# A change to a kernel

A Trainium2 kernel in raw Bass. Each change is traced through the code before it is run; then its result is given, and at the end why.

## The inputs

From the reference program:

~~~python
D_MODEL = 2048
BATCH = 1
SEQ = 256
DEPTH = 1
CHUNK = 64
GDN_HEAD_DIM = 128
GDN_WIDTH = D_MODEL // 2
GDN_HEADS = GDN_WIDTH // GDN_HEAD_DIM
SC_WIDTH = D_MODEL - GDN_WIDTH
GDN_CONV = 4
SC_CONV = 3
FFN_CONV = 3
N_MEM = 256
XATTN_HEADS = 4
XATTN_HEAD_DIM = D_MODEL // XATTN_HEADS
D_FF = ((8 * D_MODEL // 3 + 255) // 256) * 256
N_MIX_IN = 4 * GDN_WIDTH + 2 * GDN_HEADS + 3 * SC_WIDTH
EPS = 1e-6
Q_BLOCK = 128
HEAD_WIDTH = 128
MLA_HEADS = (D_MODEL // 2) // HEAD_WIDTH
MLA_NOPE_DIM = 128
MLA_ROPE_DIM = 64
MLA_V_DIM = 128
MLA_QK_DIM = MLA_NOPE_DIM + MLA_ROPE_DIM
MLA_Q_RANK = 768
MLA_KV_RANK = 512
MLA_WIDTH = MLA_HEADS * MLA_V_DIM
FOX_HEADS = (D_MODEL // 2) // HEAD_WIDTH
FOX_HEAD_DIM = HEAD_WIDTH
FOX_WIDTH = FOX_HEADS * FOX_HEAD_DIM
D_MIX = MLA_WIDTH + FOX_WIDTH
ROPE_THETA = 10000.0
NORM_EPS = 1e-6
IN_SPLITS = (MLA_Q_RANK, MLA_KV_RANK, MLA_ROPE_DIM, MLA_WIDTH,
             FOX_WIDTH, FOX_WIDTH, FOX_WIDTH, FOX_HEADS, FOX_WIDTH)
def setup_inputs(seed=0):
    out = dict(first_inputs(seed))
    for name, value in second_inputs(seed + 1).items():
        if name != "x":
            out[name + "_2"] = value
    return out
def setup_inputs(seed=0):
    import zlib
    import numpy as np
    out = dict(_drawn_inputs(seed))
    spreads = {}
    factors = {'gdn_out_norm': 7.736,
     'xattn_norm': 8.0,
     'mem_norm': 8.0,
     'ffn_norm': 4.529,
     'g_q_latent_2': 8.0,
     'g_kv_latent_2': 6.037,
     'g_post_2': 30.931,
     'b_forget_2': 64.0}
    for name, (base, spread) in spreads.items():
        noise = np.random.default_rng([zlib.crc32(name.encode()), seed]).standard_normal(out[name].shape)
        drawn = base * np.exp(spread * noise) if base else spread * noise
        out[name] = __import__('jax').numpy.asarray(drawn.astype(out[name].dtype))
    for name, factor in factors.items():
        out[name] = (out[name] * factor).astype(out[name].dtype)
    return out
~~~

## The kernel

This version passes the check below. Parts that the changes do not touch are left out, as marked.

~~~python
import concourse.bass as bass
from concourse import mybir
from contextlib import ExitStack
import numpy as np
F32 = mybir.dt.float32
F32R = mybir.dt.float32r
I32 = mybir.dt.int32
ALU = mybir.AluOpType
ACT = mybir.ActivationFunctionType
AX = mybir.AxisListType
P = 128
S = 256
# ... lines 13 to 32 left out
UNIT0, CHUNK0 = {}, {}
_u = _b = 0
for _name, _n, _k in STREAM:
    UNIT0[_name], CHUNK0[_name] = _u, _b // BLK
# ... lines 37 to 46 left out
N_COLS = _at
CST, _at = {}, 0
# ... lines 49 to 51 left out
    CST[_name] = _at
    _at += _n
N_CST = _at
# ... lines 55 to 59 left out
NORM, SQ0, TN0, _s, _t = {}, {}, {}, 0, 0
for _i, (_name, _n) in enumerate((("mem", 8), ("mix", 8), ("xa", 8), ("ffn", 8), ("pre", 8),
                                  ("gq", 3), ("gkv", 2), ("post", 8))):
# ... lines 63 to 69 stand in the diff
RK_COL = 96
def sl(start, n):
    return slice(start, start + n) if isinstance(start, int) else bass.ds(start, n)
def build_program(nc, wst, xT, memT, cols_d, cst_d, pos_d, out_d):
    ctx = ExitStack()
    with ctx:
# ... lines 76 to 85 left out
        qkv = at("qkv", 128, [24, S])
        y = at("y", 160, [KT, S])
        cst = at("cst", 176, [N_CST])
        cols = at("cols", 183.75, [N_COLS])
        tn = at("tn", 186, [4, S])
        acc = at("acc", 190, [2, S])
        sq = at("sq", 192, [2, S])
        rr = at("rr", 194, [S])
        cy = at("cy", 195, [2, S])
        cz = at("cz", 197, [2, S])
        cw = at("cw", 199, [2, S])
        cv = at("cv", 201, [2, S])
# ... lines 98 to 102 left out
        inv, invT, lv = at("inv", 90, [4, P]), at("invT", 92, [4, P]), at("lv", 94, [4, P])
        vs, zs, vb = at("vs", 152, [2, S]), at("zs", 154, [2, S]), at("vb", 156, [4, P])
        kd, qd = at("kd", 158, [2, P]), at("qd", 159, [2, P])
# ... lines 106 to 116 left out
        qnope, qrope = at("qnope", 128, [8, S]), at("qrope", 136, [4, S])
# ... lines 118 to 124 left out
        acc2 = at("acc2", 195, [2, S])
        qmask = at("qmask", 195, [2, S])
# ... lines 127 to 130 left out
        ident = cst[:, CST["ident"]:CST["ident"] + P]
        epsq = cst[:, CST["epsq"]:CST["epsq"] + P]
        ones = cst[:, CST["ones"]:CST["ones"] + P]
# ... lines 134 to 136 left out
        def c1(name, parts=slice(0, P)):
            return cst[parts, CST[name]:CST[name] + 1]
        def col(name, i=0, parts=slice(0, P)):
            return cols[parts, sl(COLS[name] + i, 1)]
        bank = [ctx.enter_context(nc.psum_tensor(f"unit{i}", [P, 2, S], F32)) for i in range(2)]
        pb = [ctx.enter_context(nc.psum_tensor(f"pb{i}", [P, 2, S], F32)) for i in range(6)]
        pb4 = [b[:, :, :].rearrange("p a (b c) -> p (a b) c", b=2) for b in pb]
        sems = {}
        def sem(name):
            if name not in sems:
                sems[name] = ctx.enter_context(nc.semaphore(name))
            return sems[name]
        raw_ready = [sem(f"raw_ready{i}") for i in range(SLOTS)]
        hi_ready, lo_ready, w_used = sem("hi_ready"), sem("lo_ready"), sem("w_used")
        evacuated = sem("evacuated")
        h_ready = sem("h_ready")
        def smc(c, n=1):
            return sm[:, sl(c, n)]
        def loop(eng, n, body, first=False):
            if first:
                body(0)
            with eng.Fori(1 if first else 0, n) as it:
                body(it)
# ... lines 160 to 165 stand in the diff
            with sp.Fori(1, N_CHUNKS // SLOTS) as it:
                for s in range(SLOTS):
                    sp.wait_ge(lo_ready, SLOTS * it + (s - SLOTS + 1))
                    sp.dma_start(raw[:, s], wst[SLOTS * it + s]).then_inc(raw_ready[s], 16)
            for c in range(N_CHUNKS // SLOTS * SLOTS, N_CHUNKS):
# ... lines 171 to 187 stand in the diff
                nc.gpsimd.tensor_tensor(acc[:, :, :], src(0), src(0), ALU.mult).then_inc(done, 1)
                with pool.Fori(1, nt) as j:
# ... lines 190 to 197 left out
            with_mem = sem("squares")
# ... lines 199 to 211 left out
            def k_squares(u):
# ... lines 213 to 216 left out
                nc.gpsimd.tensor_copy(sq[:, :, :], qkv[:, sl(2 * u + 8, 2), :]).then_inc(ks, 1)
# ... lines 218 to 242 left out
            ps = sem("pre_squares")
            def gains(name, j):
                return cols[:, sl(COLS[name] + 2 * j, 2)].unsqueeze(2).to_broadcast([P, 2, S])
            def pre_squares(j):
                first = isinstance(j, int)
# ... lines 248 to 261 left out
                pool.wait_ge(ps, k + 1)
                step(to[:, :, :], to[:, :, :], to[:, :, :], ALU.mult)
                pool.wait_ge(ps, k + 2)
                if not first:
                    step(acc2[:, :, :], acc2[:, :, :], sq[:, :, :], ALU.add)
                    pool.wait_ge(ps, 5 * j + 3)
# ... lines 268 to 271 left out
            sum_squares("gq", pair(lat), lambda j: pool.wait_ge(evacuated, j + (UNIT0["lat"] + 1)), nt=3)
            pool.wait_ge(sem("rms_ready"), NORM["gq"])
            sum_squares("gkv", pair(lat, 6), lambda j: pool.wait_ge(evacuated, j + (UNIT0["lat"] + 4)), nt=2)
            def mla_pair(it):
                pool.wait_ge(evacuated, UNIT0["ukv"] + 8)
                if not isinstance(it, int):
                    pool.wait_ge(sem("ca_pv"), 2 * it - 1)
                nc.gpsimd.tensor_copy(qpair[:, :, :], qnope[:, sl(2 * it, 2)]).then_inc(sem("qpair_ready"), 1)
                nc.gpsimd.tensor_copy(vpair[:, :, :], vm[:, :, sl(256 * it, 256)]).then_inc(sem("vpair_ready"), 1)
            loop(pool, 4, mla_pair, first=True)
            ro, done = sem("post_scaled"), sem("squares")
            def post(j):
                first = isinstance(j, int)
                s0 = SQ0["post"]
                pool.wait_ge(evacuated, j + (UNIT0["out"] + 1))
                yp = pair(y)(j)
                nc.gpsimd.tensor_tensor((acc if first else sq)[:, :, :], yp, yp, ALU.mult).then_inc(done, 1)
                if not first:
                    pool.wait_ge(done, 2 * j + s0)
# ... lines 291 to 300 stand in the diff
                pool.wait_ge(sem("out_pool"), 2 * n + 1)
                nc.gpsimd.tensor_tensor(xp, xp, yp, ALU.add).then_inc(sem("out_pool"), 1)
        @block.tensor
        def _(pe):
            def mm(out, lhsT, rhs, start=True, stop=True):
                return nc.tensor.matmul(out, lhsT, rhs, start=start, stop=stop, skip_group_check=True)
            def turn(out, in_, idn):
                return nc.tensor.transpose(out, in_, idn)
            def unit(name, it, n, j, K=KT, tokens=False, src=None, hwait=None, step=None,
# ... lines 310 to 313 left out
                if isinstance(it, int):
                    blk0 += it * n * K
                    if UNIT0[name] + n * it + j >= 2:
                        pe.wait_ge(evacuated, UNIT0[name] + n * it + j - 1)
                else:
                    pe.wait_ge(evacuated, n * it + (u - 1))
                per = 0 if isinstance(it, int) else n * K // BLK
                for k in range(K):
# ... lines 322 to 328 left out
                    if hwait is not None:
                        pe.wait_ge(h_ready, hwait + k + 1)
                    if gwait is not None and k % 2 == 0:
# ... lines 332 to 351 left out
                    if step is not None and sub % 2 == 1:
                        step(K // BLK * 2 * j + k // 2)
            def token_sums(a, out):
                for t in range(2):
                    for i in range(2):
# ... lines 357 to 362 stand in the diff
                mm(pb[5][:, 0, :], ones, acc[:, 0, :], True, False)
                last = mm(pb[5][:, 0, :], ones, acc[:, 1, :], False, True)
                if columns:
                    last = token_sums(acc, pb[5][:, 1, 0:2])
                last.then_inc(sem("norm_sum"), 1)
            def gdn(g, it):
                if g == 1:
# ... lines 370 to 373 left out
                    for b in range(4):
                        kb, qb = (t[:, b // 2, (b % 2) * P:(b % 2 + 1) * P] for t in (kn, qn))
                        last = mm(pb4[1][:, b], kb, qb)
                    last.then_inc(sem("grams"), 1)
                elif g == 2:
                    pe.wait_ge(sem("head_rows"), 4 * it + 4)
# ... lines 380 to 396 stand in the diff
                    if l == 0:
                        pe.wait_ge(sem("inv0_copied"), it + 1)
# ... lines 399 to 418 left out
                elif g == 17:
                    pe.wait_ge(sem("new_copied"), 2 * it + 1)
                    pe.wait_ge(sem("kd_ready"), it + 1)
# ... lines 422 to 469 left out
            def ca(a, kind, it):
                def n(k):
                    return 2 * k * it + (k if kind == "mla" else 0)
                if a == 0:
                    if kind == "fox":
                        pe.wait_ge(sem("forget_rows"), 2 * it)
# ... lines 476 to 479 left out
                    else:
                        pe.wait_ge(sem("mla_q_masked"), 2 * it + 2)
# ... lines 482 to 496 left out
                else:
# ... lines 498 to 500 left out
                    v = fv if kind == "fox" else vpair
                    for i in range(2):
                        for m in range(2):
# ... lines 504 to 510 stand in the diff
                    norm_sum(norm, columns=columns)
                unit(name, 0, 2, 1, **kw)
                with pe.Fori(1, count // 2) as it:
# ... lines 514 to 542 left out
            pe.wait_ge(sem("k_norm"), 1)
# ... lines 544 to 590 left out
            last.then_inc(sem("norm_sum"), 1)
# ... lines 592 to 612 left out
            def fox(it):
# ... lines 614 to 618 left out
                for j in range(4):
                    unit("fox", it, 4, j, tokens=j == 3, step=step)
            fox(0)
            with pe.Fori(1, 4) as it:
                fox(it)
# ... lines 624 to 631 stand in the diff
                return nc.scalar.activation(out, in_, func, bias=bias, scale=scale, **kw)
            def split(c, per=0, it=0):
                if isinstance(it, int):
# ... lines 635 to 641 left out
                A(w_hi[:, s], raw[:, s], ACT.Copy).then_inc(hi_ready, 1)
            def units(name, it, n, evac=None, react=None, K=KT, after=None):
                m = n * K // BLK
                for j in range(n):
                    for i in range(K // BLK):
                        if react is not None:
                            react(j, i)
                        if i == K // BLK - 1 and evac is not None:
                            evac(j)
                        split(CHUNK0[name] + j * K // BLK + i + SLOTS, m, it)
                    if after is not None:
                        after(j)
            def done(name, it, n, j, K=KT):
                act.wait_ge(w_used, n * K // BLK * it + (CHUNK0[name] + (j + 1) * K // BLK))
            def norm_rms(name, width, out=rr, column=None):
                act.wait_ge(sem("norm_sum"), NORM[name])
# ... lines 658 to 673 left out
            def phase(name, count, n=2, evac=None, first=None, last=None, K=KT, after=None):
# ... lines 675 to 692 left out
                if up_ > lo_:
                    with act.Fori(lo_, up_) as it:
                        units(name, it, n, ev(it), K=K, after=af(it))
                if last is not None:
                    units(name, its - 1, n, ev(its - 1), re, K=K)
# ... lines 698 to 708 stand in the diff
            norm_rms("mix", D)
            act.wait_ge(evacuated, UNIT0["ba"] + 1)
            r = rows
            A(r[0:8, 2], r[0:8, 1], ACT.Abs, bias=col("dtb", 0, slice(0, 8))).then_inc(sem("ba_act"), 1)
            A(r[32:40, 0], r[32:40, 1], ACT.Sigmoid).then_inc(sem("ba_act"), 1)
            A(sm[0:8, EA_COL:EA_COL + 1], col("alog", 0, slice(0, 8)), ACT.Exp).then_inc(sem("ba_act"), 1)
            act.wait_ge(sem("ba_act"), 1)
            A(r[0:8, 2], r[0:8, 2], ACT.Exp, scale=-1.0).then_inc(sem("ba_act"), 1)
            split(CHUNK0["ba"] + SLOTS + 1)
# ... lines 718 to 726 stand in the diff
                    for t in range(2):
                        A(c[:, t], b[:, t], ACT.Copy, scale=col("gconv", 24 * 3 + (4 * it + (2 * j + t))))\
                            .then_inc(sem("qkv_tap0"), 1)
# ... lines 730 to 736 stand in the diff
                act.wait_ge(sem("k_summed"), 4)
                A(smc(RK_COL, 16), pb[3][:, 0, 0:16], ACT.Sqrt, bias=c1("eps")).then_inc(sem("k_rms"), 1)
            qkv_body(5, k_norm)
            act.wait_ge(sem("k_rows"), 1)
            A(rows[32:40, 1], pb[2][0:8, 0, :], ACT.Copy).then_inc(sem("k_rows_copied"), 1)
            act.wait_ge(sem("ba_dve"), 7)
            A(smc(EG_COL, 8), smc(G_COL + 8, 8), ACT.Exp).then_inc(sem("ba_act"), 1)
            def gdn(g, it):
                if g == 2:
                    act.wait_ge(sem("dec_args"), 6 * it + 6)
                    A(dec[:, :, :], dec[:, :, :], ACT.Exp).then_inc(sem("dec_ready"), 1)
# ... lines 748 to 760 stand in the diff
                elif g in (16, 19):
                    n = (g - 16) // 3
                    act.wait_ge(sem(f"new{n}"), it + 1)
                    A(vn[:, :, :].rearrange("p (i n) c -> p n i c", n=2)[:, n], pb4[3 * n][:, 0:2], ACT.Copy)\
                        .then_inc(sem("new_copied"), 1)
                elif g == 17:
                    act.wait_ge(sem("state"), it + 1)
                    A(s1[:, :, :], pb4[1][:, 0:2], ACT.Copy).then_inc(sem("state_copied"), 1)
# ... lines 769 to 775 left out
            def gdn_unit(it, fills=False):
                def react(j, i):
                    for s in (8 * j + 2 * i, 8 * j + 2 * i + 1):
                        if s in GDN_SLOT:
                            gdn(GDN_SLOT[s], it)
                    if fills and j == 3 and i > 0:
                        fill_y(i - 1)
                def evac(j):
# ... lines 784 to 805 stand in the diff
            def xa(a, h):
                if a == 0:
                    act.wait_ge(sem("xa_nmax"), 2 * h + 2)
                    for t in range(2):
                        A(pr[:, t], pb[0][:, t], ACT.Exp, bias=smc(NMAX + t), scale=XSC,
                          accum_out=smc(RSUM + t)).then_inc(sem("xa_exp"), 1)
                elif a == 1:
                    act.wait_ge(sem("xa_turned"), h + 1)
                    A(pT[:, 0:2], pb[1][:, :, :], ACT.Copy).then_inc(sem("xa_prob_copied"), 1)
            units("xq", 0, 2, lambda j: norm_rms("xa", D) if j == 0 else None)
            def xq_react(it):
                def react(j, i):
                    if (j, i) == (0, 0):
                        xa(0, it - 1)
                    elif (j, i) == (0, 2):
                        xa(1, it - 1)
                    elif isinstance(it, int) and j == 1 and i > 0:
                        fill_o(i - 1)
# ... lines 824 to 835 left out
            for s, nt in enumerate(SEGS):
                name = f"up{s}"
                g0 = sum(SEGS[:s]) // 2
                def evac(it, j):
# ... lines 840 to 845 left out
                def after(it, j):
                    act.wait_ge(evacuated, 2 * it + (UNIT0[name] + j + 1))
                    if j == 0:
                        A(cz[:, :], cy[:, :], ACT.Silu).then_inc(sem("gate_ready"), 1)
                    else:
                        act.wait_ge(sem("gated"), it + (g0 + 1))
                        A(g_hi[:, sl(2 * it, 2)], cv[:, :], ACT.Copy).then_inc(sem("g_hi_ready"), 1)
# ... lines 853 to 860 left out
                act.wait_ge(sem("norm_sum"), NORM["pre"])
# ... lines 862 to 869 left out
            def lat_react(it):
                def react(j, i):
                    if (it, j, i) == (1, 0, 2):
                        act.wait_ge(sem("rope_dve"), 8)
                        A(qm[:, :], sinr[:, :], ACT.Abs).then_inc(sem("rope_act"), 1)
                        A(sinr[:, :], sinr[:, :], ACT.Sin).then_inc(sem("rope_act"), 1)
                        act.wait_ge(sem("rope_act"), 1)
                        A(cosr[:, :], qm[:, :], ACT.Sin, bias=c1("hpi"), scale=-1.0).then_inc(sem("rope_act"), 1)
                    elif (it, j, i) == (2, 0, 1):
                        fill_latent("gq", 0, 4)
                    elif (it, j, i) == (2, 0, 2):
                        fill_latent("gq", 4, 6)
                    elif (it, j, i) == (2, 1, 1):
                        fill_latent("gkv", 0, 4, 6)
# ... lines 884 to 906 left out
            def ca(a, kind, it):
# ... lines 908 to 914 left out
                elif a == 1:
                    act.wait_ge(sem("ca_turned"), n(1))
                    A(pT2[:, 0:2], pb[3][:, :, :], ACT.Copy).then_inc(sem("ca_prob_copied"), 1)
            def fox_react(it, fox=True, mla=True):
                def react(j, i):
                    q = 4 * j + i
                    if q in CA_FOX and fox:
                        ca(CA_FOX[q], "fox", it)
                    elif q in CA_MLA and mla:
                        ca(CA_MLA[q], "mla", it)
                    elif not mla and j == 3 and i > 0:
                        fill_o2(i - 1)
                return react
            def fox_evac(it):
                def evac(j):
                    if j == 2:
                        act.wait_ge(evacuated, 4 * it + (UNIT0["fox"] + 3))
# ... lines 932 to 936 left out
            def gm_evac(j):
                act.wait_ge(evacuated, UNIT0["gm"] + j + 1)
                A(gg[:, j % 2], gg[:, j % 2], ACT.Silu).then_inc(sem("gate2_ready"), 1)
            def fill_o2(g):
                if g < 2:
                    act.wait_ge(sem("ca_o"), 8)
                else:
                    act.wait_ge(sem("o_gated"), 2 * g - 2)
                fill("o2", CHUNK0["out"], g, y)
# ... lines 946 to 951 stand in the diff
            V = nc.vector
            def tt(out, a, b, op):
                return V.tensor_tensor(out, a, b, op)
            def split(c, per=0, it=0):
                if isinstance(it, int):
# ... lines 957 to 962 left out
            def units(name, it, n, evac=None, react=None, K=KT, after=None):
                m = n * K // BLK
                for j in range(n):
                    for i in range(K // BLK):
                        if react is not None:
                            react(j, i)
                        if i == K // BLK - 1:
                            evac(j)
                        split(CHUNK0[name] + j * K // BLK + i + SLOTS, m, it)
                    if after is not None:
                        after(j)
# ... lines 974 to 976 left out
            def copy_to(name, it, n, j, out, K=KT):
                b = done(name, it, n, j, K)
                V.tensor_copy(out, b[:, :, :]).then_inc(evacuated, 1)
# ... lines 980 to 1043 left out
            def taps(name, b, acc_, wcol, n, base, shifted=None):
                for q in range(2 * n):
                    tap, t = q // 2, q % 2
                    if tap:
                        dve.wait_ge(sem(name), base + (q - 1))
                    V.scalar_tensor_tensor(acc_[:, t, tap + 1:], b[:, t, :S - tap - 1], wcol(tap, t),
                                           acc_[:, t, tap + 1:], ALU.mult, ALU.add)\
                        .then_inc(*((evacuated, 1) if q == 2 * n - 1 and shifted is None else (sem(name), 1)))
            dve.wait_ge(sem("cols_in"), 16)
# ... lines 1053 to 1056 left out
            phase("xk", 8, lambda it, j: scale_to("xk", it, 2, j, kx[:, sl(4 * it + 2 * j, 2)]),
                  first=lambda: rsqrt("mem", column=R_COL))
# ... lines 1059 to 1068 left out
            tt(r[:, 1], bank[UNIT0["ba"] % 2][:, 0], rr[:, :], ALU.mult).then_inc(evacuated, 1)
# ... lines 1070 to 1086 left out
            def qkv_evac(it):
                def evac(j):
                    b = scale_bank("qkv", it, 2, j)
                    dve.wait_ge(sem("qkv_tap0"), 4 * it + (2 * j + 2))
                    taps("qkv_taps", b, (cy, cz)[j],
                         lambda tap, t: col("gconv", 24 * (2 - tap) + (4 * it + (2 * j + t))), 3, 10 * it + 5 * j)
                return evac
            with dve.Fori(0, 4) as it:
                units("qkv", it, 2, qkv_evac(it))
# ... lines 1096 to 1105 stand in the diff
            dve.wait_ge(b_dve, 8)
            V.scalar_tensor_tensor(smc(NBEG_COL, 8), smc(B_COL + 8, 8), -1.0, smc(EG_COL, 8),
                                   ALU.mult, ALU.mult).then_inc(b_dve, 1)
            dve.wait_ge(b_dve, 9)
            dve.wait_ge(sem("k_norm"), 2)
            tt(smc(NBEG_COL, 8), smc(NBEG_COL, 8), smc(RK_COL + 8, 8), ALU.mult).then_inc(b_dve, 1)
            dve.wait_ge(b_dve, 10)
            def lev(l):
# ... lines 1114 to 1127 stand in the diff
                        V.tensor_scalar(dec[:, b], pb4[2][:, b], smc(G_COL + (b % 2) * 8 + b // 2 + 2 * it), 0.0,
                                        ALU.subtract, ALU.min).then_inc(sem("dec_args"), 1)
                    for i in range(2):
                        tt(smc(KD_ARG + i), pb4[2][:, 2 * i, P - 1:P], smc(G_COL + i + 2 * it), ALU.subtract)\
# ... lines 1132 to 1140 left out
                    tt(aT[:, :, :], aT[:, :, :], pb4[3], ALU.mult).then_inc(sem("a_steps"), 1)
# ... lines 1142 to 1144 left out
                    tt(invT[:, :, :], ident.unsqueeze(1).to_broadcast([P, 4, P]), lv[:, :, :], ALU.subtract)\
                        .then_inc(sem("inv0_ready"), 1)
                    dve.wait_ge(sem("inv0_ready"), it + 1)
# ... lines 1148 to 1153 left out
                    dve.wait_ge(sem("att_ready"), 3 * it + 1)
                    tt(attT[:, :, :], attT[:, :, :], causT.unsqueeze(1).to_broadcast([P, 4, P]), ALU.mult)\
# ... lines 1156 to 1169 stand in the diff
                elif 5 <= g < 16:
                    l = (g - 5) // 2
                    dve.wait_ge(sem("level_update"), 6 * it + (l + 1))
                    if l < 5:
                        tt(inv[:, :, :], inv[:, :, :], pb4[2], ALU.subtract).then_inc(sem("inv_updated"), 1)
                    tt(invT[:, :, :], invT[:, :, :], pb4[3], ALU.subtract).then_inc(sem("inv_updated"), 1)
# ... lines 1176 to 1180 left out
                elif g == 21:
                    dve.wait_ge(sem("out_rms"), it + 1)
                    V.reciprocal(osq[:, :, :], osq[:, :, :]).then_inc(sem("out_rsqrt"), 1)
# ... lines 1184 to 1190 left out
            def gdn_unit(it, fills=False):
                def react(j, i):
                    for s in (8 * j + 2 * i, 8 * j + 2 * i + 1):
                        if s in GDN_SLOT:
                            gdn(GDN_SLOT[s], it)
                    if fills and j == 3 and i > 0:
                        fill_y("y", i - 1)
                def evac(j):
                    if j < 3:
                        scale_to("gdn", it, 4, j, (zs, cy, cz)[j][:, :])
                        return
                    cs = sem("sc_scaled")
                    dve.wait_ge(evacuated, 4 * it + (UNIT0["gdn"] + 3))
                    tt(cz[:, :], cz[:, :], both(rr), ALU.mult).then_inc(cs, 1)
# ... lines 1205 to 1222 stand in the diff
            XSC = 512 ** -0.5
            def xa(a, h):
                if a == 0:
                    dve.wait_ge(sem("xa_scores"), h + 1)
                    V.tensor_reduce(smc(NMAX, 2), pb[0][:, :, :], AX.X, ALU.max, negate=True).then_inc(sem("xa_nmax"), 1)
                    dve.wait_ge(sem("xa_nmax"), 2 * h + 1)
                    V.tensor_scalar(smc(NMAX, 2), smc(NMAX, 2), XSC, None, ALU.mult).then_inc(sem("xa_nmax"), 1)
                    dve.wait_ge(sem("xa_exp"), 2 * h + 2)
                    V.reciprocal(smc(RINV, 2), smc(RSUM, 2)).then_inc(sem("xa_rinv"), 1)
                    dve.wait_ge(sem("xa_rinv"), h + 1)
                    for t in range(2):
                        V.tensor_scalar(pr[:, t], pr[:, t], smc(RINV + t), None, ALU.mult).then_inc(sem("xa_prob"), 1)
                elif a == 2:
                    dve.wait_ge(sem("xa_pv"), h + 1)
                    for q in range(2):
                        V.tensor_copy(y[:, sl(4 * h + 2 * q, 2)], pb[2 + q][:, :, :]).then_inc(sem("xa_o"), 1)
# ... lines 1239 to 1243 left out
            def xq_react(it):
                def react(j, i):
                    if (j, i) == (0, 0):
                        xa(0, it - 1)
                    elif (j, i) == (1, 0):
                        xa(2, it - 1)
                    elif isinstance(it, int) and j == 1:
                        fill_y("o", i - 1)
# ... lines 1252 to 1260 left out
            for s, nt in enumerate(SEGS):
                name = f"up{s}"
                g0 = sum(SEGS[:s]) // 2
                def evac(it, j):
# ... lines 1265 to 1273 left out
                def after(it, j):
                    if j == 1:
                        dve.wait_ge(sem("g_hi_ready"), it + (g0 + 1))
                        gt = sl(2 * it, 2)
                        tt(g_lo[:, gt], cv[:, :], g_hi[:, gt].bitcast(F32), ALU.subtract)\
                            .then_inc(sem("g_ready"), 1)
# ... lines 1280 to 1321 left out
            def lat_react(it):
                def react(j, i):
                    if (it, j, i) == (0, 1, 2):
                        rope_angles()
                    elif it == 1:
                        if j == 0:
                            for k in range(4 * i, 4 * i + 4):
                                V.scalar_tensor_tensor(x[:, k], x[:, k], col("fin", k), rf[:, :], ALU.mult,
                                                       ALU.mult).then_inc(sem("x_final"), 1)
                        elif i == 0:
                            dve.wait_ge(sem("rope_act"), 3)
                            V.tensor_scalar(sinr[:, :], sinr[:, :], c1("sgn"), None, ALU.mult).then_inc(rd, 1)
                    elif (it, j) == (2, 0) and i in (1, 2):
                        dve.wait_ge(evacuated, UNIT0["lat"] + 3)
                        fill_scaled("gq", 4 * i - 4, min(4 * i, 6), lat, "gq", lh_hi, lh_lo)
                    elif (it, j, i) == (2, 1, 1):
                        dve.wait_ge(evacuated, UNIT0["lat"] + 5)
                        fill_scaled("gkv", 0, 4, lat[:, 6:10], "gkv", lh_hi, lh_lo, 6)
# ... lines 1340 to 1346 left out
            def rope_key():
                dve.wait_ge(rd, 9)
                dve.wait_ge(evacuated, UNIT0["lat"] + 6)
# ... lines 1350 to 1361 left out
            def forget_rest():
# ... lines 1363 to 1366 left out
                V.tensor_tensor_scan(r[0:8, 0, 0:P], ones[0:8, :], r[0:8, 3, 0:P], 0.0, ALU.mult, ALU.add).then_inc(fd, 1)
# ... lines 1368 to 1370 left out
                V.tensor_tensor_scan(r[0:8, 0, P:S], ones[0:8, :], r[0:8, 3, P:S], sm[0:8, EA_COL:EA_COL + 1],
                                     ALU.mult, ALU.add).then_inc(fd, 1)
# ... lines 1373 to 1387 stand in the diff
                                V.tensor_scalar(db[:, 2 * i + t], pb[2][:, i],
                                                smc(C_COL + 8 * t + i - 2 + 2 * it), -1.0,
# ... lines 1390 to 1393 left out
                        for i in range(2):
                            dve.wait_ge(cd, 10 * it + (i - 3))
                            V.scalar_tensor_tensor(db[:, 2 * i:2 * i + 2], pb[i][:, :, :], P ** -0.5,
# ... lines 1397 to 1405 stand in the diff
                                                   cmask, ALU.mult, ALU.add).then_inc(cd, 1)
                        dve.wait_ge(cd, 10 * it + 2)
                    V.tensor_reduce(smc(NMAX, 4), db[:, :, :], AX.X, ALU.max, negate=True).then_inc(sem("ca_nmax"), 1)
                    dve.wait_ge(sem("ca_exp"), n(4))
                    V.reciprocal(smc(RINV, 4), smc(RSUM, 4)).then_inc(sem("ca_rinv"), 1)
# ... lines 1411 to 1417 left out
                else:
                    dve.wait_ge(sem("ca_pv"), n(1))
                    if fox:
                        dve.wait_ge(sem("fg_ready"), it)
                        tt(y[:, sl(2 * it - 2, 2)], pb[5][:, :, :], fg[:, :], ALU.mult).then_inc(sem("ca_o"), 1)
                    else:
                        V.tensor_copy(y[:, sl(2 * it + 8, 2)], pb[5][:, :, :]).then_inc(sem("ca_o"), 1)
            rsqrt("gq", out=rq)
            def uq_evac(u):
                if u % 2:
                    dve.wait_ge(w_used, CHUNK0["uq"] + 6 * (u + 1) // BLK)
                else:
                    dve.wait_ge(sem("mid_chunk"), u // 2 + 1)
                to = qnope[:, 2 * u:2 * u + 2] if u < 4 else lat[:, 2 * u - 8:2 * u - 6]
                tt(to, bank[(UNIT0["uq"] + u) % 2][:, :, :], both(rq), ALU.mult).then_inc(evacuated, 1)
# ... lines 1433 to 1445 left out
            for u in range(8):
                if u in (2, 4):
                    for p in range(u - 2, u):
                        tt(qrope[:, p], lat[:, p], cosr[:, :], ALU.mult).then_inc(qd_, 1)
# ... lines 1450 to 1452 left out
                        tt(qrope[:, p], qrope[:, p], tn[:, p], ALU.add).then_inc(qd_, 1)
# ... lines 1454 to 1464 left out
            def fox_react(it, fox=True, mla=True):
                def react(j, i):
                    q = 4 * j + i
                    if q in CA_FOX and fox:
                        ca(CA_FOX[q], "fox", it)
                    elif q in CA_MLA and mla:
                        ca(CA_MLA[q], "mla", it)
                    elif not mla and j == 3 and i > 0:
                        fill_y("o2", i - 1)
                return react
            def fox_evac(it):
                def evac(j):
# ... lines 1477 to 1489 left out
                yy = y[:, 8 + 2 * j:10 + 2 * j]
                tt(yy, yy, gg[:, j % 2], ALU.mult).then_inc(sem("o_gated"), 1)
# ... lines 1492 to 1501 stand in the diff
                if j:
                    dve.wait_ge(od, j)
                    xp = x[:, 2 * j - 2:2 * j]
                    tt(xp, xp, y[:, 2 * j - 2:2 * j], ALU.add).then_inc(sem("out_dve"), 1)
# ... lines 1506 to 1533 left out
    def units(a, width=BW):
        k, n = a.shape
        blocks.append(a.reshape(k // P, P, n // width, width).transpose(2, 0, 1, 3).reshape(-1, P, width))
# ... lines 1537 to 1615 left out
~~~

## The check

Each version is built for the chip and then run in the instruction-level simulator with its race detector on. The run must end, and the outputs must be finite and agree with the reference within bounds. A version can fail by a data race, a semaphore race, a deadlock, NaN or inf, wrong values, a read of memory that it has not written, or a refusal by the build. The simulator fills memory that was never written with NaN and refuses most reads of bytes that still belong to an earlier tile.

## Change 1, to the kernel above

~~~diff
--- before.py
+++ after.py
@@ -63,7 +63,7 @@
     NORM[_name], SQ0[_name], TN0[_name] = _i + 1, _s, _t
     _s += 2 * _n - 1 if _name != "pre" else 0
     _t += 2 * _n
-GDN_SLOT = {0: 1, 1: 2, 6: 3, 7: 4, 8: 5, 9: 6, 10: 7, 12: 8, 13: 9, 14: 10, 15: 11, 17: 12, 18: 13,
+GDN_SLOT = {0: 1, 1: 2, 8: 3, 9: 4, 10: 5, 11: 6, 12: 7, 13: 8, 14: 9, 15: 10, 16: 11, 17: 12, 18: 13,
             19: 14, 20: 15, 22: 16, 24: 17, 25: 18, 27: 19, 29: 20, 30: 21}
 G_COL, B_COL, EG_COL, NBEG_COL, KD_ARG, KD_COL, EA_COL = 0, 16, 32, 40, 48, 50, 52
 NMAX, RSUM, RINV, C_COL, R_COL, RF_COL, R2_COL, RKV_COL = 60, 64, 68, 72, 88, 90, 92, 94
@@ -160,6 +160,7 @@
         block = ctx.enter_context(nc.Block())
         @block.sync
         def _(sp):
+            sp.dma_start(cols[:, :], cols_d).then_inc(sem("cols_in"), 16)
             for s in range(SLOTS):
                 sp.dma_start(x[:, 4 * s:4 * s + 4, :], memT[:, 4 * s:4 * s + 4, :]).then_inc(sem(f"mem_in{s}"), 16)
                 sp.dma_start(raw[:, s], wst[s]).then_inc(raw_ready[s], 16)
@@ -171,17 +172,19 @@
                 sp.wait_ge(lo_ready, c - SLOTS + 1)
                 sp.dma_start(raw[:, c % SLOTS], wst[c]).then_inc(raw_ready[c % SLOTS], 16)
             for g in range(4):
-                if g < 3:
+                if g < 2:
                     sp.wait_ge(sem("out_dve"), 2 * g + 2)
+                elif g == 2:
+                    sp.wait_ge(sem("out_dve"), 5)
+                    sp.wait_ge(sem("out_pool"), 2)
                 else:
-                    sp.wait_ge(sem("out_pool"), 4)
+                    sp.wait_ge(sem("out_pool"), 6)
                 t = slice(4 * g, 4 * g + 4)
                 sp.dma_start(out_d[:, t, :], x[:, t, :]).then_inc(sem("stored"), 16)
             sp.wait_ge(sem("stored"), 64)
         @block.gpsimd
         def _(pool):
             pool.dma_start(cst[:, :], cst_d).then_inc(sem("cst_in"), 16)
-            pool.dma_start(cols[:, :], cols_d).then_inc(sem("cols_in"), 16)
             def sum_squares(name, src, ready, nt=8):
                 done, s0 = sem("squares"), SQ0[name]
                 ready(0)
@@ -291,10 +294,12 @@
                     nc.gpsimd.tensor_tensor(acc[:, :, :], acc[:, :, :], sq[:, :, :], ALU.add).then_inc(done, 1)
                 pool.wait_ge(done, 1 + s0 if first else 2 * j + (s0 + 1))
                 nc.gpsimd.tensor_tensor(yp, yp, gains("post", j), ALU.mult).then_inc(ro, 1)
-            loop(pool, 8, post, first=True)
+            loop(pool, 7, post, first=True)
+            pool.wait_ge(sem("last_squares"), 1)
+            nc.gpsimd.tensor_tensor(y[:, 14:16], y[:, 14:16], gains("post", 7), ALU.mult).then_inc(ro, 1)
             pool.wait_ge(sem("rsqrt_ready"), NORM["post"])
             pool.wait_ge(ro, 8)
-            for n, j in enumerate((6, 7)):
+            for n, j in enumerate((5, 6, 7)):
                 yp, xp = pair(y)(j), pair(x)(j)
                 nc.gpsimd.tensor_tensor(yp, yp, rr[:, :].unsqueeze(1).to_broadcast([P, 2, S]), ALU.mult)\
                     .then_inc(sem("out_pool"), 1)
@@ -357,6 +362,7 @@
                         last = mm(out[:, t:t + 1], a[:, i, t * P:(t + 1) * P], ones[:, 0:1], i == 0, i == 1)
                 return last
             def norm_sum(name, nt=8, columns=False):
+                pe.wait_ge(sem("cst_in"), 16)
                 pe.wait_ge(sem("squares"), SQ0[name] + 2 * nt - 1)
                 if NORM[name] > 1:
                     pe.wait_ge(sem("rms_ready"), NORM[name] - 1)
@@ -380,17 +386,17 @@
                     mm(pb4[2], ones[0:8, :], rows[0:8, 2:4, :].rearrange("p a b -> p (a b)"))
                     mm(pb4[3], ones[32:40, :], rows[32:40, 2:4, :].rearrange("p a b -> p (a b)"))\
                         .then_inc(sem("rows_spread"), 1)
+                elif g == 3:
+                    pe.wait_ge(sem("inv0_ready"), it + 1)
+                    for b in range(4):
+                        last = turn(pb4[0][:, b], invT[:, b], ident)
+                    last.then_inc(sem("inv0_turned"), 1)
                     for i in range(2):
                         turn(pb4[4][:, i], kn[:, i, 0:P], ident)
                     pe.wait_ge(sem("pair_ready"), 4 * it + 3)
                     for b in range(4):
                         last = turn(pb4[5][:, b], vs[:, b // 2, (b % 2) * P:(b % 2 + 1) * P], ident)
                     last.then_inc(sem("kv_token_major"), 1)
-                elif g == 3:
-                    pe.wait_ge(sem("inv0_ready"), it + 1)
-                    for b in range(4):
-                        last = turn(pb4[0][:, b], invT[:, b], ident)
-                    last.then_inc(sem("inv0_turned"), 1)
                 elif g < 16 and g % 2 == 0:
                     l = (g - 4) // 2
                     pe.wait_ge(sem("level_part"), 6 * it + (l + 1))
@@ -504,7 +510,6 @@
                             last = mm(pb[5][:, i, :], v[:, m, i * P:(i + 1) * P], pT2[:, 2 * i + m, :],
                                       m == 0, m == 1)
                     last.then_inc(sem("ca_pv"), 1)
-            pe.wait_ge(sem("cst_in"), 16)
             def phase(name, count, norm=None, hwait=None, columns=False, **kw):
                 unit(name, 0, 2, 0, hwait=hwait, **kw)
                 if norm is not None:
@@ -624,8 +629,13 @@
             for j in range(4):
                 unit("gm", 0, 4, j, step=lambda s: ca(FOX_AT[s], "fox", 4) if s in FOX_AT else None)
             phase("out", 8, hwait=HFILL["o2"])
-            norm_sum("post")
-        CA_FOX, CA_MLA = {1: 0, 4: 1, 6: 2}, {8: 0, 11: 1, 13: 2}
+            pe.wait_ge(sem("squares"), SQ0["post"] + 13)
+            mm(pb[5][:, 0, :], ones, acc[:, 0, :], True, False)
+            mm(pb[5][:, 0, :], ones, acc[:, 1, :], False, False)
+            pe.wait_ge(sem("last_squares"), 1)
+            mm(pb[5][:, 0, :], ones, acc2[:, 0, :], False, False)
+            mm(pb[5][:, 0, :], ones, acc2[:, 1, :], False, True).then_inc(sem("norm_sum"), 1)
+        CA_FOX, CA_MLA = {0: -1, 1: 0, 4: 1, 6: 2}, {7: -1, 8: 0, 11: 1, 13: 2}
         @block.scalar
         def _(act):
             def A(out, in_, func, bias=0.0, scale=1.0, **kw):
@@ -698,11 +708,10 @@
                     last(3)
             for c in range(SLOTS):
                 split(c)
-                if c == 0:
-                    act.wait_ge(sem("cst_in"), 16)
-                    act.wait_ge(sem("cols_in"), 16)
                 for k in range(4 * c, 4 * c + 4):
                     hi("mem", k, h_hi[:, k], None)
+            act.wait_ge(sem("cst_in"), 16)
+            act.wait_ge(sem("cols_in"), 16)
             phase("xk", 8, first=lambda: norm_rms("mem", D, column=R_COL))
             phase("xv", 8, last=lambda g: fill("mix", CHUNK0["ba"], g))
             split(CHUNK0["ba"] + SLOTS)
@@ -718,9 +727,10 @@
             act.wait_ge(sem("ba_dve"), 1)
             A(r[0:8, 2], r[0:8, 2], ACT.Ln).then_inc(sem("ba_act"), 1)
             def qkv_body(it, extra=None):
+                def react(j, i):
+                    if (j, i) == (1, 1) and extra is not None:
+                        extra()
                 def evac(j):
-                    if j == 1 and extra is not None:
-                        extra()
                     act.wait_ge(sem("bank_scaled"), 2 * it + (j + 1))
                     b = bank[(UNIT0["qkv"] + j) % 2]
                     c = (cy, cz)[j]
@@ -730,7 +740,7 @@
                 def after(j):
                     act.wait_ge(evacuated, 2 * it + (UNIT0["qkv"] + j + 1))
                     A(qkv[:, sl(4 * it + 2 * j, 2)], (cy, cz)[j][:, :], ACT.Silu).then_inc(sem("qkv_ready"), 1)
-                units("qkv", it, 2, evac, after=after)
+                units("qkv", it, 2, evac, react, after=after)
             with act.Fori(0, 5) as it:
                 qkv_body(it)
             def k_norm():
@@ -748,13 +758,13 @@
                     A(qd[:, :, :], pb4[2].rearrange("p (i n) c -> p n i c", n=2)[:, 1], ACT.Exp)\
                         .then_inc(sem("q_decay"), 1)
                     A(smc(KD_COL, 2), smc(KD_ARG, 2), ACT.Exp).then_inc(sem("k_decay"), 1)
+                elif g == 3:
+                    act.wait_ge(sem("inv0_turned"), it + 1)
+                    A(inv[:, :, :], pb4[0], ACT.Copy).then_inc(sem("inv0_copied"), 1)
                     act.wait_ge(sem("kv_token_major"), it + 1)
                     for b in range(4):
                         A(vb[:, b], pb4[5][:, b], ACT.Copy, scale=smc(B_COL + (b % 2) * 8 + b // 2 + 2 * it))\
                             .then_inc(sem("kv_scaled"), 1)
-                elif g == 3:
-                    act.wait_ge(sem("inv0_turned"), it + 1)
-                    A(inv[:, :, :], pb4[0], ACT.Copy).then_inc(sem("inv0_copied"), 1)
                 elif 4 <= g < 16 and g % 2 == 0:
                     act.wait_ge(sem("level_product"), 6 * it + ((g - 4) // 2 + 1))
                     A(lp[:, :, :], pb4[1], ACT.Copy).then_inc(sem("level_copied"), 1)
@@ -784,22 +794,23 @@
                     if j == 0:
                         act.wait_ge(evacuated, 4 * it + (UNIT0["gdn"] + 1))
                         A(zs[:, :], zs[:, :], ACT.Silu).then_inc(sem("z_ready"), 1)
-                    elif j == 3:
+                def after(j):
+                    if j == 3:
                         act.wait_ge(evacuated, 4 * it + (UNIT0["gdn"] + 4))
                         for t in range(2):
                             A(cv[:, t], cw[:, t], ACT.Copy, scale=col("sconv", 8 * 2 + (2 * it + t)))\
                                 .then_inc(sem("sc_tap0"), 1)
-                return react, evac
+                return react, evac, after
             def fill_y(g):
                 act.wait_ge(sem("gdn_y"), 2 * g + 2)
                 act.wait_ge(sem("sc_y"), g + 1)
                 fill("y", CHUNK0["mixo"], g, y)
             act.wait_ge(sem("qkv_ready"), 12)
             with act.Fori(0, 3) as it:
-                react, evac = gdn_unit(it)
-                units("gdn", it, 4, evac, react)
-            react, evac = gdn_unit(3, fills=True)
-            units("gdn", 3, 4, evac, react)
+                react, evac, after = gdn_unit(it)
+                units("gdn", it, 4, evac, react, after=after)
+            react, evac, after = gdn_unit(3, fills=True)
+            units("gdn", 3, 4, evac, react, after=after)
             fill_y(3)
             phase("mixo", 8, last=lambda g: fill("xa", CHUNK0["xq"], g))
             XSC = 512 ** -0.5
@@ -946,6 +957,7 @@
             units("gm", 0, 4, gm_evac, fox_react(4, mla=False))
             fill_o2(3)
             phase("out", 8, last=lambda g: None)
+            A(smc(R2_COL), c1("eps"), ACT.Sqrt)
             norm_rms("post", D)
         @block.vector
         def _(dve):
@@ -1096,10 +1108,12 @@
             dve.wait_ge(sem("ba_cols"), 2)
             V.tensor_copy(smc(G_COL, 16), pb[5][:, 0, 0:16]).then_inc(b_dve, 1)
             V.tensor_copy(smc(B_COL, 16), pb[4][:, 0, 0:16]).then_inc(b_dve, 1)
-            with dve.Fori(4, 6) as it:
-                units("qkv", it, 2, qkv_evac(it))
-            dve.wait_ge(sem("k_rms"), 1)
-            V.reciprocal(smc(RK_COL, 16), smc(RK_COL, 16)).then_inc(sem("k_norm"), 1)
+            units("qkv", 4, 2, qkv_evac(4))
+            def k_norm(j, i):
+                if (j, i) == (1, 2):
+                    dve.wait_ge(sem("k_rms"), 1)
+                    V.reciprocal(smc(RK_COL, 16), smc(RK_COL, 16)).then_inc(sem("k_norm"), 1)
+            units("qkv", 5, 2, qkv_evac(5), k_norm)
             dve.wait_ge(sem("k_rows_copied"), 1)
             tt(r[32:40, 0], r[32:40, 0], r[32:40, 1], ALU.mult).then_inc(sem("k_norm"), 1)
             dve.wait_ge(sem("ba_act"), 6)
@@ -1114,14 +1128,17 @@
                 return levT[:, l:l + 1, :].to_broadcast([P, 4, P])
             def level_part(l):
                 tt(lv[:, :, :], lev(l + 1), aT[:, :, :], ALU.mult).then_inc(sem("level_part"), 1)
+            def head_rows(it, ahead=0):
+                for i in range(2):
+                    for p0 in (0, 32):
+                        ps = slice(p0, p0 + 8)
+                        V.tensor_scalar(r[ps, 2 + i], r[ps, 0],
+                                        cst[ps, sl(CST["ident"] + p0 + i + 2 * ahead + 2 * it, 1)], None,
+                                        ALU.mult).then_inc(sem("head_rows"), 1)
+            head_rows(0)
             def gdn(g, it):
-                if g == 1:
-                    for i in range(2):
-                        for p0 in (0, 32):
-                            ps = slice(p0, p0 + 8)
-                            V.tensor_scalar(r[ps, 2 + i], r[ps, 0],
-                                            cst[ps, sl(CST["ident"] + p0 + i + 2 * it, 1)], None, ALU.mult)\
-                                .then_inc(sem("head_rows"), 1)
+                if g == 16 and not isinstance(it, int):
+                    head_rows(it, 1)
                 elif g == 2:
                     dve.wait_ge(sem("rows_spread"), it + 1)
                     for b in range(4):
@@ -1156,14 +1173,15 @@
                         .then_inc(sem("att_ready"), 1)
                     dve.wait_ge(sem("q_decay"), it + 1)
                     tt(qd[:, :, :], qn[:, :, P:2 * P], qd[:, :, :], ALU.mult).then_inc(sem("att_ready"), 1)
-                    dve.wait_ge(sem("k_decay"), it + 1)
-                    dve.wait_ge(sem("kv_token_major"), it + 1)
-                    for i in range(2):
-                        a = V.tensor_scalar(kd[:, i], pb4[4][:, i], smc(KD_COL + i), smc(RK_COL + i + 2 * it),
-                                            ALU.mult, ALU.mult)
-                    a.then_inc(sem("kd_ready"), 1)
                 elif 4 <= g < 16 and g % 2 == 0:
                     l = (g - 4) // 2
+                    if l == 0:
+                        dve.wait_ge(sem("k_decay"), it + 1)
+                        dve.wait_ge(sem("kv_token_major"), it + 1)
+                        for i in range(2):
+                            a = V.tensor_scalar(kd[:, i], pb4[4][:, i], smc(KD_COL + i), smc(RK_COL + i + 2 * it),
+                                                        ALU.mult, ALU.mult)
+                        a.then_inc(sem("kd_ready"), 1)
                     if l < 5:
                         dve.wait_ge(sem("level_product"), 6 * it + (l + 1))
                         level_part(l + 1)
@@ -1205,18 +1223,20 @@
                     dve.wait_ge(cs, it + 1)
                     b = done("gdn", it, 4, j)
                     tt(cw[:, :], b[:, :, :], cz[:, :], ALU.mult).then_inc(evacuated, 1)
-                    dve.wait_ge(sem("sc_tap0"), 2 * it + 2)
-                    taps("sc_taps", cw, cv, lambda tap, t: col("sconv", 8 * (1 - tap) + (2 * it + t)), 2, 4 * it,
-                         shifted=True)
-                    dve.wait_ge(sem("sc_taps"), 4 * it + 4)
-                    tt(y[:, sl(4 * it + 2, 2)], cv[:, :], cy[:, :], ALU.mult).then_inc(sem("sc_y"), 1)
-                return react, evac
+                def after(j):
+                    if j == 3:
+                        dve.wait_ge(sem("sc_tap0"), 2 * it + 2)
+                        taps("sc_taps", cw, cv, lambda tap, t: col("sconv", 8 * (1 - tap) + (2 * it + t)), 2,
+                             4 * it, shifted=True)
+                        dve.wait_ge(sem("sc_taps"), 4 * it + 4)
+                        tt(y[:, sl(4 * it + 2, 2)], cv[:, :], cy[:, :], ALU.mult).then_inc(sem("sc_y"), 1)
+                return react, evac, after
             dve.wait_ge(sem("qkv_ready"), 12)
             with dve.Fori(0, 3) as it:
-                react, evac = gdn_unit(it)
-                units("gdn", it, 4, evac, react)
-            react, evac = gdn_unit(3, fills=True)
-            units("gdn", 3, 4, evac, react)
+                react, evac, after = gdn_unit(it)
+                units("gdn", it, 4, evac, react, after=after)
+            react, evac, after = gdn_unit(3, fills=True)
+            units("gdn", 3, 4, evac, react, after=after)
             fill_y("y", 3)
             dve.wait_ge(sem("x_again"), 16)
             phase("mixo", 8, lambda it, j: add_x("mixo", it, 2, j), last=lambda g: fill_x("xa", "mixo", g))
@@ -1373,15 +1393,19 @@
             def ca(a, kind, it):
                 cd = sem("ca_logits")
                 fox = kind == "fox"
+                if a == -1:
+                    for i in range(2):
+                        if fox:
+                            V.tensor_scalar(r[0:8, 2 + i], r[0:8, 0],
+                                            cst[0:8, sl(CST["ident"] + i - 2 + 2 * it, 1)],
+                                            None, ALU.mult).then_inc(sem("forget_rows"), 1)
+                        else:
+                            V.tensor_scalar(qmask[:, i], qrope[:, sl(it, 1)].rearrange("p a b -> p (a b)"),
+                                            c1(f"head{i}"), None, ALU.mult).then_inc(sem("mla_q_masked"), 1)
                 def n(k):
                     return 2 * k * it + (0 if fox else k)
                 if a == 0:
                     if fox:
-                        d0 = 10 * it - 8
-                        for i in range(2):
-                            V.tensor_scalar(r[0:8, 2 + i], r[0:8, 0],
-                                            cst[0:8, sl(CST["ident"] + i - 2 + 2 * it, 1)],
-                                            None, ALU.mult).then_inc(sem("forget_rows"), 1)
                         dve.wait_ge(sem("ca_scores"), n(1))
                         for i in range(2):
                             for t in range(2):
@@ -1397,9 +1421,6 @@
                                                    db[:, 2 * i:2 * i + 2], ALU.mult, ALU.add).then_inc(cd, 1)
                         dve.wait_ge(cd, 10 * it)
                     else:
-                        for i in range(2):
-                            V.tensor_scalar(qmask[:, i], qrope[:, sl(it, 1)].rearrange("p a b -> p (a b)"),
-                                            c1(f"head{i}"), None, ALU.mult).then_inc(sem("mla_q_masked"), 1)
                         dve.wait_ge(sem("ca_scores"), n(1))
                         for i in range(2):
                             V.scalar_tensor_tensor(db[:, 2 * i:2 * i + 2], pb[i][:, :, :], 192 ** -0.5,
@@ -1492,10 +1513,12 @@
             units("gm", 0, 4, gm_evac, fox_react(4, mla=False))
             fill_y("o2", 3)
             phase("out", 8, lambda it, j: copy_to("out", it, 2, j, y[:, sl(4 * it + 2 * j, 2)]), last=lambda g: None)
+            dve.wait_ge(evacuated, UNIT0["out"] + 8)
+            tt(acc2[:, :, :], y[:, 14:16], y[:, 14:16], ALU.mult).then_inc(sem("last_squares"), 1)
             rsqrt("post")
             od = sem("out_dve_steps")
-            for j in range(7):
-                if j < 6:
+            for j in range(6):
+                if j < 5:
                     dve.wait_ge(sem("post_scaled"), j + 1)
                     yp = y[:, 2 * j:2 * j + 2]
                     tt(yp, yp, both(rr), ALU.mult).then_inc(od, 1)
~~~

### Trace

1. Hunks in order.
 - GDN_SLOT: g=3..11 move to slots 8..16.
 - sync: `cols` DMA (sem `cols_in`) moves here from gpsimd. Store g=2 waits `out_dve` 5 and `out_pool` 2; g=3 waits `out_pool` 6.
 - gpsimd: `loop(pool, 7, post)`, a `last_squares` wait, gains on y[:,14:16], tail pairs 5, 6, 7.
 - PE: `cst_in` wait moves into `norm_sum`; kn and vs turns (pb4[4], pb4[5]) move from g=2 to g=3; the post sum is spelled out on pb[5] with acc and acc2. After PE's block, `CA_FOX` and `CA_MLA`, read by ACT's and DVE's `fox_react`, gain entries of -1.
 - ACT: later cst/cols waits, `k_norm` as a react, vb copies to g=3, `sc_tap0` in `after`, a spare Sqrt into R2_COL.
 - DVE: qkv 4 and 5 unrolled, `head_rows` ahead by one, kd to g=4, short-conv taps in `after`, an `a == -1` block in `ca`, `last_squares` into acc2, final loop of 6.

2. Store and tail counts. Pool squares: post(0) gives 1 and j=1..6 give 2 each, so 13, which matches `SQ0["post"] + 13`. `post_scaled` reaches 7 plus 1 = 8, which matches `pool.wait_ge(ro, 8)`. DVE `range(6)` scales pairs 0..4 and adds at j=1..5, so `out_dve` ends at 5. Store g=2 holds tiles 8..11, pairs 4 and 5: `out_dve` 5 and `out_pool` 2. Store g=3 holds pairs 6 and 7: `out_pool` 6. All agree.

3. Could `acc2` be overwritten while PE reads it as `qmask` (both at 195)? DVE writes it after `evacuated >= UNIT0["out"] + 8`, which follows PE's later out matmuls; the Trainium skill's tensor-engine page states that matmuls start and complete in program order, so the qmask reads are over. The matmuls on acc2 wait on `last_squares`, and Pool's in-place gain on y[:,14:16] waits on the same increment, after DVE's read. Closed. In pb[5] the single `True` start comes first and the three others accumulate; the earlier DVE reads of pb[5] raised `ca_o`, which precedes the `h_ready` counts of the out phase through `fill_o2`.

4. `cols` on the sync queue: DVE begins with `wait_ge(sem("cols_in"), 16)`. ACT now waits only after the `hi("mem", ...)` calls. Whether `hi` reads `cols` is decided by lines left out; the `tn` buffer and `TN0` counts fit a gain applied on DVE, but that is not printed. The xk phase on ACT starts after both waits. `norm_sum` carries PE's `cst_in` wait ahead of the first use of `ones`.

5. qkv 5. ACT's `k_norm` at (1,1) waits `k_summed` 4. By then ACT has split through block 4 + 0 + SLOTS ahead, so PE holds weights for the rest of qkv. DVE waits `k_rms` at (1,2), one block later. Does either starve PE? PE's unit 11 needs unit 9 evacuated, done in trip 4. No cycle shows; the place where PE adds to `k_summed` is left out.

6. `head_rows`. One call before the loop gives 4; g=16 of trips 0, 1, 2 gives 8, 12, 16. PE at g=2 waits `4 * it + 4`: 4, 8, 12, 16. The write for it+1 follows DVE's g=2 wait `rows_spread >= it + 1`, so PE has read the old rows. Trip 3 has an int `it` and adds none. Column offset `2 * ahead + 2 * it` gives 2, 4, 6. Closed.

7. g=3 and g=4. PE turns invT, then kn and vs, raising `kv_token_major`; ACT copies inv, then waits `kv_token_major`; DVE reads pb4[4] at g=4 after the same wait. PE's g=4 needs `inv0_copied` only, raised before ACT's new wait, and PE's g=17 still waits `kd_ready`. No circle among the three.

8. Short conv. DVE evac(3) raises `evacuated`, ACT `after(3)` writes cv and raises `sc_tap0`, DVE `after(3)` consumes it. Neither engine needs the other between its evac and its after. `fill_y(2)` in trip 3 needs `sc_y` 3, given by trip 2. Closed.

9. The -1 steps. `CA_MLA = {7: -1, 8: 0, 11: 1, 13: 2}` makes DVE's `fox_react` call `ca(-1, "mla", it)` at q=7. On ACT the printed branches are `elif a == 1` with no else, so -1 emits nothing there. On DVE the body begins

 `if a == -1:` ... `def n(k):` ... `if a == 0:` ... `else:`

 The new block ends without a return, and the chain after it is a separate `if`. What does a=-1 select there? Not `a == 0`. The last arm is `else: dve.wait_ge(sem("ca_pv"), n(1))`, at the same indentation as `if a == 0`. Lines 1411 to 1417 between them are left out; a=1 has to have its own arm in them, since `CA_FOX` and `CA_MLA` also call a=1, and -1 was not a value in the old code. The printed text sends -1 to the `else`.

10. Running it by hand. Fox unit it=0 has mla only. At q=7 DVE writes qmask twice (`mla_q_masked` = 2), then falls into `else`: n(1) = 2·1·0 + 1 = 1, so it waits `ca_pv >= 1`. Who raises `ca_pv`? PE, at `last.then_inc(sem("ca_pv"), 1)`, in the final arm of its own `ca`, after products with pT2. `pT2[:, 0:2]` comes from ACT's copy after `ca_turned`, a transpose of the probabilities. Those come from exponentials that need `ca_nmax`, and `ca_nmax` is raised by DVE's `ca(0, "mla", 0)` at q=8, behind the blocked wait on DVE's in-order stream.

11. Could an earlier increment meet the wait? Fox first runs at it=1, and the count scheme (mla it gives 2it+1, fox it gives 2it) puts the first `ca_pv` increment at mla it=0. Pool's `wait_ge(sem("ca_pv"), 2 * it - 1)` fits: 1 is mla 0's own product. So nothing frees DVE. Trip 1's fox step would repeat it at q=0: n(1) = 2, fox 1's own product. Other engines then stop too, since DVE's splits for later blocks no longer come.

12. Weighing. The tail counts, head rows, moved turns and short conv close on printed lines. ACT's early `hi` is a possible race only if its hidden body reads `cols` or `cst`. The fall-through in DVE's `ca` is met on every schedule, unless a hidden arm catches -1; a wait for a result that depends on the waiter's own later instructions is forecast to hang in fox unit 0.

Verdict before the run: it deadlocks (chance of passing: 12 in 100).

### Result

The version deadlocked.

~~~text
DeadlockException: Deadlock detected!
simulate(): machine quiescent with 60 timeline(s) still parked — deadlock:
  core 0 I-11222: parked on SemWait { wait: SyncWait { sync_type: semaphore, id: 210, ant_name: Some("ca_nmax"), wait_mode: sem_ge_imm, wait_value: Some(1), wait_reg: None }, receive_overhead_ns: 8 }
  core 0 I-14049: parked on SemWait { wait: SyncWait { sync_type: semaphore, id: 137, ant_name: Some("ca_pv"), wait_mode: sem_ge_imm, wait_value: Some(1), wait_reg: None }, receive_overhead_ns: 7 }
[cut]
~~~

## Trying a fix

Steps 9 and 10 found it: DVE's `ca(-1, "mla", 0)` falls into the last `else`, the parked `ca_pv` wait for 1. The engine parked on `ca_nmax` 1 waits for DVE's later step 0. The -1 block must end the call for both kinds, so one `return` suffices.

~~~diff
--- before.py
+++ after.py
@@ -1403,4 +1403,5 @@
                             V.tensor_scalar(qmask[:, i], qrope[:, sl(it, 1)].rearrange("p a b -> p (a b)"),
                                             c1(f"head{i}"), None, ALU.mult).then_inc(sem("mla_q_masked"), 1)
+                    return
                 def n(k):
                     return 2 * k * it + (0 if fox else k)
~~~

With the return, step -1 only prepares `qmask` or the forget rows; DVE reaches step 0 and raises `ca_nmax`, and `ca_o` again counts one per head pair. Earlier row and mask readers finished before the previous `ca_scores` wait. The return adds no count. Risk remains in what the hang hid: the forget rows made one block earlier against the scans of `forget_rest`, and the new tail around `acc2`, whose printed counts agree. Chance of passing: 88 in 100.

The patched version passed the check.

The run confirms that the `return` cures the hang, and it passed the simulator's check; it was not run on a chip. It gives up nothing of the change and adds no order. The message names no engine for the parked `ca_pv` wait, and Pool's `mla_pair` also waits for 2·1 − 1 = 1; that it is DVE's rests on the trace of step 10. That earlier readers finished before the previous `ca_scores` wait is likely only; it rests on left-out lines.

## Why change 1 failed

The deciding rule is in the code: an engine's in-order stream may not wait for a result that depends on its own later instruction. Before the change -1 was not a step, and the masks and rows were written inside step 0, so no preparing call could reach the output step's wait. A chip would hang too; the Trainium skill's page on debugging hangs names unsatisfiable semaphore waits as a usual cause.

The trace in hindsight. Steps 9 to 11 decided it; the counts 1 for mla unit 0 and 2 for fox unit 1 recount correctly. Step 7 is false in "PE's g=4 needs `inv0_copied` only": that branch also has `pe.wait_ge(sem("level_part"), 6 * it + (l + 1))`, 6·it + 1 at l = 0. Step 8's "Neither engine needs the other between its evac and its after" is not shown: `units` runs a `split` there on both engines, the waits in it are left out, and DVE's likely needs ACT's `hi_ready`. ACT's own `split` comes before its `after`, so no circle shows.

Step 9 inferred the a=1 arm from left-out lines; the passing run agrees with it. Steps 4 and 5 left the body of `hi` and the `k_summed` increment open. The patched version leaves both places as they were and passed the simulator's check, so the check raises neither; for the chip that settles nothing.

To carry over. When a new step number is added to a dispatch function, follow it through every later branch, above all a bare `else`, and see whether the wait found there needs a result from that engine's own later instructions.
